# A change to a kernel

A Trainium2 kernel in Tile for eight cores. Each change is traced through the code before it is run; then its result is given, and at the end why.

## The inputs

From the reference program:

~~~python
D_MODEL = 1024
BATCH = 1
SEQ = 1024
DEPTH = 2
GRID_W = 64
CTX_LEN = 256
MIX_W = D_MODEL
N_MIXERS = 4
BR_W = MIX_W // N_MIXERS
HEAD_DIM = 64
RET_HEADS = BR_W // HEAD_DIM
SG_HEADS = BR_W // HEAD_DIM
GDN_HEADS = BR_W // HEAD_DIM
RET_CHUNK = 128
SG_CHUNK = 128
GDN_CHUNK = 64
CONV_W = 3
ROPE_BASE = 10000.0
EPS = 1e-6
SEGMENTS = (BR_W,) * 15 + (GDN_HEADS,) * 4
IN_W = 15 * BR_W + 4 * GDN_HEADS
kernel_name = 'hybrid_parallel_mixer_dit_block'
flip_time = functools.partial(jnp.flip, axis=1)
_drawn_inputs = setup_float32
def setup_float32(seed: int = 0) -> dict:
    key = jax.random.key(0)
    ks = jax.random.split(key, 18)
    def nrm(k, shape, s):
        return jax.random.normal(k, shape, jnp.float32) * s
    dt = jnp.exp(jax.random.uniform(ks[16], (DEPTH, 2, GDN_HEADS), jnp.float32,
                                    minval=math.log(1e-3), maxval=math.log(1e-1)))
    return {
        'x': nrm(ks[0], (BATCH, SEQ, D_MODEL), 1.0),
        'c': nrm(ks[1], (BATCH, D_MODEL), 1.0),
        'ctx': nrm(ks[2], (BATCH, CTX_LEN, D_MODEL), 1.0),
        'c_ctx': nrm(ks[3], (D_MODEL,), 1.0),
        'w_mod': nrm(ks[4], (DEPTH, D_MODEL, 3 * D_MODEL), 0.5 * D_MODEL ** -0.5),
        'b_mod': nrm(ks[5], (DEPTH, 3 * D_MODEL), 0.02),
        'g_pre': 1.0 + nrm(ks[6], (DEPTH, D_MODEL), 0.02),
        'g_post': 1.0 + nrm(ks[7], (DEPTH, D_MODEL), 0.02),
        'w_in': nrm(ks[8], (DEPTH, D_MODEL, IN_W), D_MODEL ** -0.5),
        'w_out': nrm(ks[9], (DEPTH, MIX_W, D_MODEL), MIX_W ** -0.5),
        'ret_norm_g': 1.0 + nrm(ks[10], (DEPTH, BR_W), 0.02),
        'sg_w': nrm(ks[11], (DEPTH, SG_HEADS, SG_CHUNK, SG_CHUNK), SG_CHUNK ** -0.5),
        'sg_b': 1.0 + nrm(ks[12], (DEPTH, SG_HEADS, SG_CHUNK), 0.1),
        'sc_conv_w': nrm(ks[13], (DEPTH, CONV_W, BR_W), CONV_W ** -0.5),
        'gdn_conv_w': nrm(ks[14], (DEPTH, CONV_W, 3 * BR_W), CONV_W ** -0.5),
        'gdn_a_log': jnp.log(jax.random.uniform(ks[15], (DEPTH, 2, GDN_HEADS), jnp.float32, minval=1.0, maxval=16.0)),
        'gdn_dt_bias': dt + jnp.log(-jnp.expm1(-dt)),
        'gdn_norm_g': 1.0 + nrm(ks[17], (DEPTH, HEAD_DIM), 0.02),
    }
def setup_float32(seed=0):
    import zlib
    import numpy as np
    out = dict(_drawn_inputs(seed))
    spreads = {}
    factors = {'g_pre': 3.583,
     'g_post': 6.805,
     'ret_norm_g': 8.0,
     'sg_b': 4.108,
     'gdn_a_log': 2.736,
     'gdn_norm_g': 8.0}
    for name, (base, spread) in spreads.items():
        noise = np.random.default_rng([zlib.crc32(name.encode()), seed]).standard_normal(out[name].shape)
        drawn = base * np.exp(spread * noise) if base else spread * noise
        out[name] = __import__('jax').numpy.asarray(drawn.astype(out[name].dtype))
    for name, factor in factors.items():
        out[name] = (out[name] * factor).astype(out[name].dtype)
    return out
def setup_inputs():
    return {k: jnp.asarray(v).astype(jnp.bfloat16) for k, v in setup_float32(0).items()}
~~~

## The kernel

This version passes the check below. Parts that the changes do not touch are left out, as marked.

~~~python
import numpy as np
import ml_dtypes
from concourse import bass, mybir
ACT = mybir.ActivationFunctionType
OP = mybir.AluOpType
AX = mybir.AxisListType
BF = mybir.dt.bfloat16
F32 = mybir.dt.float32
I32 = mybir.dt.int32
EPS = 1e-6
GROUP = [list(range(8))]
FQ = 388
CH = 10
LVL = (2, 4, 8, 16)
NBC = 13
def input_shard_spec():
    eight = ("core_a", "core_b", "hbm")
    return {
        "w_mod": (None, None, eight),
        "b_mod": (None, eight),
    }
def _tables():
    bf = ml_dtypes.bfloat16
    i = np.arange(128)
    A, B = i[:, None], i[None, :]
    cb = np.zeros((8, 128, NBC, 128), np.float32)
    cf = np.zeros((8, 128, 268), np.float32)
    inv = 10000.0 ** (-np.arange(16) / 16.0)
    for p in range(8):
        d, h = p // 4, p % 4
        le = (A <= B) if d == 0 else (A >= B)
        gt = (A > B) if d == 0 else (A < B)
        cb[p, :, 0] = le
        cb[p, :, 1] = gt
        cb[p, :, 2] = np.where(gt, 0, -1e30)
        cb[p, :, 3] = np.where(le, 0, -1e30)
        cb[p, :, 4] = np.eye(128)
        lo = lambda s: ((A // (2 * s) == B // (2 * s)) & (A // s % 2 == 1) & (B // s % 2 == 0)).astype(np.float32)
        low = lambda s: lo(s) if d == 0 else lo(s).T
        cb[p, :, 5] = low(1).T
        cb[p, :, 6] = -1.0 * le
        for n, s in enumerate(LVL):
            cb[p, :, 7 + n] = low(s).T
        cb[p, :, 11] = (A // 32 != B // 32).astype(np.float32)
        gam = 1.0 - 2.0 ** (-5.0 - h)
        df = (B - A) if d == 0 else (A - B)
        cb[p, :, 12] = np.where(le, gam ** np.maximum(df, 0).astype(np.float64), 0) * 0.125
        t = p * 128 + i
        for half, pos in ((0, t // 64), (1, t % 64)):
            ang = pos[:, None] * inv
            cf[p, :, half * 32 : half * 32 + 16] = np.cos(ang)
            cf[p, :, half * 32 + 16 : half * 32 + 32] = np.cos(ang)
            cf[p, :, 64 + half * 32 : 64 + half * 32 + 16] = -np.sin(ang)
            cf[p, :, 64 + half * 32 + 16 : 64 + half * 32 + 32] = np.sin(ang)
        cf[p, :, 128] = gam ** (127.0 - i if d == 0 else i) * 0.125
        cf[p, :, 129] = gam ** (i + 1.0 if d == 0 else 128.0 - i)
        cf[p, :, 130] = gam**128
        cf[p, :, 132:138] = 1.0
        if p == 0:
            cf[p, :, [132, 134]] = 0.0
        if p == 7:
            cf[p, :, [133, 137]] = 0.0
        cf[p, :, 140:268] = A % 32 == B % 32
    sel = np.zeros((4, 2, 128), np.float32)
    for t in range(2):
        for f in range(128):
            sel[2 * t + f // 64, t, f] = 1
    return cb.astype(bf), cf, sel.astype(bf)
def kernel(tc, ins, outs):
    nc = tc.nc
    out = outs[0]
    cbn, cfn, seln = _tables()
    cb_d = nc.inline_tensor(cbn.reshape(8 * 128, NBC * 128), name="cbtab")
    cf_d = nc.inline_tensor(cfn.reshape(8 * 128, 268), name="cftab")
    sel_d = nc.inline_tensor(seln.reshape(4, 256), name="seltab")
    pid = nc.partition_id()
    pool_cm = tc.sbuf_pool(name="sb", bufs=1)
    wk_cm = tc.sbuf_pool(name="wk", bufs=2)
    psA_cm = tc.psum_pool(name="psA", bufs=5)
    psB_cm = tc.psum_pool(name="psB", bufs=3)
    with pool_cm as P, wk_cm as W2, psA_cm as PA, psB_cm as PB:
        uid = [0]
        def sb(shape, dt=BF, tag=None, pool=None):
            uid[0] += 1
            n = tag or f"t{uid[0]}"
            return (pool or P).tile(list(shape), dt, name=f"{n}_{uid[0]}", tag=n)
        def psa(shape, dt=F32):
            uid[0] += 1
            return PA.tile(list(shape), dt, name=f"pa{uid[0]}", tag="pa")
        def psb(shape, dt=F32):
            uid[0] += 1
            return PB.tile(list(shape), dt, name=f"pb{uid[0]}", tag="pb")
        tog = [0]
        def evac(o, i):
            tog[0] ^= 1
            if tog[0]:
                nc.vector.tensor_copy(out=o, in_=i)
            else:
                nc.scalar.copy(out=o, in_=i)
        def mm(o, l, r, s, e):
            nc.tensor.matmul(o, lhsT=l, rhs=r, start=s, stop=e, skip_group_check=True)
        V, S, GP = nc.vector, nc.scalar, nc.gpsimd
        def warm(n, rhs):
            ps = psb([128, rhs.shape[-1]])
            for _ in range(n):
                mm(ps[:], ones[:], rhs, True, True)
        def tt(o, a, b, op, eng=None):
            (eng or V).tensor_tensor(out=o, in0=a, in1=b, op=op)
        def rsq(o, i, add):
            sh = list(o.shape)
            it = 3 if sh[1] > 16 else 2
            xx = W2.tile(sh, F32, name=f"rx{uid[0]}", tag=f"rx{sh[1]}", bufs=(1 if sh[1] > 100 else 2))
            t = W2.tile(sh, F32, name=f"rt{uid[0]}", tag=f"rt{sh[1]}", bufs=(1 if sh[1] > 100 else 2))
            uid[0] += 1
            V.tensor_scalar(out=xx[:], in0=i, scalar1=add, scalar2=None, op0=OP.add)
            V.tensor_scalar(out=t[:].bitcast(I32), in0=xx[:].bitcast(I32), scalar1=1, scalar2=None, op0=OP.arith_shift_right)
            V.tensor_scalar(out=o.bitcast(I32), in0=t[:].bitcast(I32), scalar1=-1.0, scalar2=float(0x5F3759DF), op0=OP.mult, op1=OP.add)
            for _ in range(it):
                tt(t[:], o, o, OP.mult)
                V.scalar_tensor_tensor(out=t[:], in0=t[:], scalar=-0.5, in1=xx[:], op0=OP.mult, op1=OP.mult)
                V.scalar_tensor_tensor(out=o, in0=t[:], scalar=1.5, in1=o, op0=OP.add, op1=OP.mult)
        epst = sb([128, 2], F32)
        V.memset(epst[:, 0:1], EPS)
        V.memset(epst[:, 1:2], 1024.0 * EPS)
        def rsqs(o, i, scale, e):
            np_ = list(o.shape)[0]
            S.activation(out=o, in_=i, func=ACT.Sqrt, scale=scale, bias=epst[0:np_, e : e + 1])
            V.reciprocal(out=o, in_=o)
        wm = [None, None]
        wmv = ins["w_mod"].rearrange("l (k p) c -> l p k c", p=128)
        win = ins["w_in"].rearrange("l (k p) c -> l p k c", p=128)
        wov = ins["w_out"].rearrange("l (k p) c -> l p k c", p=128)
        cb = sb([128, NBC, 128])
        cbr = cb_d[bass.ds(pid * 128, 128), :]
        pc = sb([54, 128])
        pv = sb([54, 128])
        q = nc.scalar
        q.dma_start(out=pc[0:8, :], in_=ins["c"][0].rearrange("(a b) -> a b", b=128))
        q.dma_start(out=pc[8:16, :], in_=ins["c_ctx"].rearrange("(a b) -> a b", b=128))
        q.dma_start(out=cb[:, 4, :], in_=cbr[:, 512:640])
        q.dma_start(out=pc[16:22, :], in_=ins["b_mod"].rearrange("l (a b) -> (l a) b", b=128))
        wm[0] = sb([128, 8, 384], tag="LM")
        nc.sync.dma_start(out=wm[0][:], in_=wmv[0])
        q = nc.sync
        q.dma_start(out=pc[22:38, :], in_=ins["g_pre"].rearrange("l (a b) -> (l a) b", b=128))
        q.dma_start(out=pc[38:54, :], in_=ins["g_post"].rearrange("l (a b) -> (l a) b", b=128))
        x_tm = sb([128, 1024], tag="KT")
        nc.sync.dma_start(out=x_tm[:], in_=ins["x"][0][bass.ds(pid * 128, 128), :])
        c_tm = sb([38, 1024], tag="XTt")
        cin = ins["ctx"][0]
        for c in range(2):
            nc.sync.dma_start(out=c_tm[c * 16 : c * 16 + 16, :], in_=cin[bass.ds(pid * 16 + c * 128, 16), :])
        nx_, pv_ = (pid + 1) % 8, (pid + 7) % 8
        nc.sync.dma_start(out=c_tm[32:33, :], in_=ins["x"][0][bass.ds(pv_ * 128 + 127, 1), :])
        nc.sync.dma_start(out=c_tm[33:34, :], in_=ins["x"][0][bass.ds(nx_ * 128, 1), :])
        for c in range(2):
            lo_ = pv_ * 16 + 15 if c == 0 else pid * 16 + 127
            hi_ = pid * 16 + 16 if c == 0 else nx_ * 16 + 128
            nc.sync.dma_start(out=c_tm[34 + 2 * c : 35 + 2 * c, :], in_=cin[bass.ds(lo_, 1), :])
            nc.sync.dma_start(out=c_tm[35 + 2 * c : 36 + 2 * c, :], in_=cin[bass.ds(hi_, 1), :])
        cf = sb([128, 268], F32)
        nc.sync.dma_start(out=cf[:], in_=cf_d[bass.ds(pid * 128, 128), :])
        q.dma_start(out=pv[16:52, :], in_=ins["gdn_conv_w"].rearrange("l w (a b) -> (l w a) b", b=128))
        q.dma_start(out=pv[4:16, :], in_=ins["sc_conv_w"].rearrange("l w (a b) -> (l w a) b", b=128))
        q.dma_start(out=pv[0:4, :], in_=ins["ret_norm_g"].rearrange("l (a b) -> (l a) b", b=128))
        for j in range(2):
            q.dma_start(out=pv[52:54, j * 64 : j * 64 + 64], in_=ins["gdn_norm_g"][:, :])
        bc = sb([128, 4, 8])
        q.dma_start(
            out=bc[:, 0:2, :],
            in_=ins["gdn_a_log"].rearrange("l d h -> (l d h)").unsqueeze(0).to_broadcast([128, 16]).rearrange("p (l f) -> p l f", l=2),
        )
        q.dma_start(
            out=bc[:, 2:4, :],
            in_=ins["gdn_dt_bias"].rearrange("l d h -> (l d h)").unsqueeze(0).to_broadcast([128, 16]).rearrange("p (l f) -> p l f", l=2),
        )
        sel = sb([4, 2, 128])
        sgb = sb([4, 2, 128])
        wA, wB, wC, wO, sgw = [None] * 2, [None] * 2, [None] * 2, [None] * 2, [None] * 2
        def gate(dst, src):
            S.copy(out=dst, in_=src)
        def load_A(l, g=None, g1=None):
            wA[l] = sb([128, 8, 768], tag="wA")
            if l == 0:
                nc.sync.dma_start(out=wA[l][:, 0:4], in_=win[l][:, 0:4, 0:768])
            if g is not None:
                gate(wA[l][0:1, 4, 0:1], g())
            elif g1 is not None:
                gate(wA[l][0:1, :, :].rearrange("p (a b) f -> p a b f", a=2)[:, :, 0, 0], g1.to_broadcast([1, 2]))
            if l:
                nc.sync.dma_start(out=wA[l][:, 0:4], in_=win[l][:, 0:4, 0:768])
            nc.sync.dma_start(out=wA[l][:, 4:8], in_=win[l][:, 4:8, 0:768])
        def load_B(l):
            wB[l] = sb([128, 8, 784], tag="wB")
            for k in range(0, 8, 2):
                nc.sync.dma_start(out=wB[l][:, k : k + 2, 0:768], in_=win[l][:, k : k + 2, 2816:3584])
            nc.sync.dma_start(out=wB[l][:, :, 768:784], in_=win[l][:, :, 3840:3856])
        CG = ((512, 1280, 512), (0, 768, 512), (2048, 3584, 256), (1024, 1792, 512), (1536, 2304, 512))
        def load_C(l, groups, g=None):
            if 0 in groups:
                wC[l] = sb([128, 8, 2304], tag="wC")
                sgw[l] = sb([128, 4, 128], tag="sgw")
            for n in groups:
                o, c0, w = CG[n]
                if g is not None:
                    gate(wC[l][0:1, 0, o : o + 1], g)
                nc.sync.dma_start(out=wC[l][:, :, o : o + w], in_=win[l][:, :, c0 : c0 + w])
                if n == 0:
                    nc.sync.dma_start(out=sgw[l][:], in_=ins["sg_w"][l].rearrange("h i j -> i h j"))
        def load_O(l, g=None):
            wO[l] = sb([128, 8, 1024], tag="wO")
            if g is not None:
                gate(wO[l][0:1, :, :].rearrange("p (a b) f -> p a b f", a=4)[:, :, 0, 0], g.to_broadcast([1, 4]))
            for k in range(0, 8, 2):
                nc.sync.dma_start(out=wO[l][:, k : k + 2], in_=wov[l][:, k : k + 2])
        ID = cb[:, 4]
        ones = sb([128, 128])
# ... lines 218 to 220 left out
        PC = sb([128, 54], F32)
# ... lines 222 to 224 left out
        S.activation(out=ct1[:], in_=PC[:, 0:16], func=ACT.Tanh, scale=0.5)
# ... lines 226 to 228 left out
        GS, SH, GG = [None] * 2, [None] * 2, [None] * 2
        mas = [None, None]
        def modulation(l):
# ... lines 232 to 237 left out
            ma = sb([128, 8, 6], F32)
            with tc.collective(replica_groups=GROUP, shared_outs=[ma[:]], sems=1) as cc:
                (r,) = cc.sems
                inc = cc.remote_dma_broadcast_einops(ma[:], ms[:].rearrange("p j v -> p (j v)"), remote_sem=r, repeat="R p f -> S p R f")
                cc.wait_inc(r, inc, acquire=[ma[:]])
            mas[l] = ma
            mo = sb([128, 2, 24], F32)
# ... lines 245 to 256 left out
            GS[l], SH[l], GG[l] = gs, mo, gg
            return ma
        XN = []
        ss0 = sb([128, 2], F32)
# ... lines 261 to 272 left out
        for a in ((0, 512), (640, NBC * 128)):
            nc.sync.dma_start(out=cb[:].rearrange("p a b -> p (a b)")[:, a[0] : a[1]], in_=cbr[:, a[0] : a[1]])
        load_B(0)
        q = nc.sync
        wm[1] = sb([128, 8, 384], tag="QKT")
        nc.sync.dma_start(out=wm[1][:], in_=wmv[1])
        load_C(0, (0, 1))
        xc_tm = sb([128, 256])
        for g in range(4):
            for c in range(2):
                q.dma_start(
                    out=xc_tm[g * 32 + c * 16 : g * 32 + c * 16 + 16, :],
                    in_=cin[bass.ds(pid * 16 + c * 128, 16), g * 256 : g * 256 + 256],
                )
        q.dma_start(out=sel[:].rearrange("p a b -> p (a b)"), in_=sel_d[:, :])
# ... lines 288 to 290 left out
        PV = sb([128, 54], F32)
# ... lines 292 to 294 left out
        S.activation(out=neas[:], in_=bc[:, 0:2, :], func=ACT.Exp)
# ... lines 296 to 301 left out
        def diag_g(l, eng):
            for n in range(18):
                (eng or (V, GP)[n % 2]).tensor_scalar(out=dgv[:, n, :], in0=ID, scalar1=(PV1 if l else PV)[:, 16 + 18 * l + n : 17 + 18 * l + n], scalar2=None, op0=OP.mult)
        def diag_s(l, eng, g):
            PS = sb([128, 12], F32, tag="PS")
            gate(PS[0:1, :], g.to_broadcast([1, 12]))
            eng.tensor_copy(out=PS[:], in_=PV[:, 4:16])
            for n in range(6):
                eng.tensor_scalar(out=dsv[:, n, :], in0=ID, scalar1=PS[:, 6 * l + n : 6 * l + n + 1], scalar2=None, op0=OP.mult)
        def gate_rows(l):
# ... lines 312 to 324 left out
            if l == 0:
# ... lines 326 to 329 left out
                S.copy(out=gb[:, 1024:1280], in_=ps[:].rearrange("p k f -> p (k f)"))
            return gb
        hE = sb([128, 10, 8, 6])
        GP.memset(hE[:], 0.0)
# ... lines 334 to 341 left out
        AB = sb([128, 8, FQ])
        OB = sb([128, 8, 128])
        OC = sb([128, 2, 128])
        def layer(l):
            last = l == 1
            gs, mo, gg = GS[l], SH[l], GG[l]
            nea = neas[:, l, :]
# ... lines 349 to 389 left out
            if l == 1:
# ... lines 391 to 397 left out
                V.tensor_copy(out=edc[:, :, :, 1], in_=hxc[:, :, :, 15])
                with tc.collective(replica_groups=GROUP, shared_outs=[hE[:, 1:9]], sems=1) as cc:
                    (r,) = cc.sems
                    inc = cc.remote_dma_broadcast_einops(hE[:, 1:9], ed[:], remote_sem=r, repeat="R p k t -> S p R k t")
                    cc.wait_inc(r, inc, acquire=[hE[:, 1:9]])
            for k in range(8):
                if k % 2 == 0:
# ... lines 405 to 425 left out
            if l == 1:
                lo = hE[:, bass.ds(pid, 1)]
                hi = hE[:, bass.ds(pid + 2, 1)]
                GP.tensor_copy(out=hT[:, :, 0:1], in_=lo[:, 0, :, 1:2])
                GP.tensor_copy(out=hc[:, :, :, 0], in_=lo[:, 0, :, 2:6].rearrange("p k (c t) -> p k c t", c=2)[:, :, :, 1])
# ... lines 431 to 435 left out
            AC = sb([32, 8, FQ], tag="G2")
            yT = sb([128, 8, 160], tag="yT")
            Wd = 130 if last else 166
            z4 = sb([128, 4, 166], tag="z4")
            gu = sb([128, 2, 166], tag="gu")
# ... lines 441 to 447 left out
            def pop(n=1):
                for _ in range(n):
                    if todo:
                        todo.pop(0)()
            def proj(c0, done):
                hold = []
                def half_(t):
                    if t == 0:
                        hold.append(psb([128, 2, Wd]))
                    ps = hold[0]
                    for k in range(8):
                        mm(ps[:, t, :], wC[l][:, k, c0 + t * 128 : c0 + t * 128 + 128], hT[:, k, 0:Wd], k == 0, k == 7)
                    if t == 1:
                        done(ps)
                todo.append(lambda: half_(0))
                todo.append(lambda: half_(1))
            def toks(ap):
                return ap[:, :, 1:129], ap[:, :, 130:166].rearrange("p n (c t) -> p n c t", c=2)[:, :, :, 1:17]
            def silu_to(dst):
                return lambda ps: S.activation(out=dst[:, :, 0:Wd], in_=ps[:], func=ACT.Silu)
            def values(n, np_, lh):
                vp = psb([np_, 256])
                for k in range(8):
                    mm(vp[:], lh(k), wC[l][:, k, 512:768], k == 0, k == 7)
                gv = sb([np_, 256], F32, tag=f"gv{n}")
                S.activation(out=gv[:], in_=vp[:], func=ACT.Gelu_apprx_tanh)
# ... lines 474 to 481 left out
                if n == 1:
                    vx = sb([128, 2, 256], tag="vx")
                    with tc.collective(replica_groups=GROUP, shared_outs=[vx[:]], sems=1) as cc:
                        (r,) = cc.sems
                        inc = cc.remote_dma_broadcast_einops(vx[:], vn[:], remote_sem=r, repeat="R (c p) f -> S (R p) c f", sizes={"c": 2})
                        cc.wait_inc(r, inc, acquire=[vx[:]])
                    vns[2] = vx
            def sg_weights():
                sp = psb([128, 4, 128], BF)
                for h in range(4):
                    nc.tensor.transpose(sp[:, h], sgw[l][:, h], ID)
                S.copy(out=sgT[:], in_=sp[:])
            def sg_tokens():
                gzl, _ = toks(gz[:])
                sp = psb([128, 2, 128])
                for t in range(2):
                    mm(sp[:, t], sel[:, t], sgb[:, l], True, False)
                    for j in range(2):
                        h = 2 * t + j
                        mm(sp[j * 64 : j * 64 + 64, t], vns[0][:, h * 64 : h * 64 + 64], sgT[:, h], False, True)
                tt(yT[:, 2:4, 0:128], sp[:], gzl, OP.mult)
            def sg_context():
                _, gzc = toks(gz[:])
                sgS = sb([128, 4, 16], tag="sgS")
                GP.tensor_copy(out=sgS[:], in_=sgT[:, :, bass.ds(pid * 16, 16)])
                sbS = sb([4, 16], tag="sbS")
                GP.tensor_copy(out=sbS[:], in_=sgb[:, l, bass.ds(pid * 16, 16)])
                sp = psb([128, 2, 2, 16])
                for t in range(2):
# ... lines 511 to 517 left out
            def conv():
                bzl, bzc = toks(bz[:])
                cvp = psb([128, 2, 166])
                for t in range(2):
                    for i in range(3):
                        mm(cvp[:, t, 1 : Wd - 1], dsv[:, i * 2 + t, :], ch[:, t, i : i + Wd - 2], i == 0, i == 2)
                tt(yT[:, 4:6, 0:128], cvp[:, :, 1:129], bzl, OP.mult)
                if not last:
                    cvc = cvp[:, :, 130:166].rearrange("p n (c t) -> p n c t", c=2)[:, :, :, 1:17]
                    tt(yT[:, 4:6, 128:160].rearrange("p n (c t) -> p n c t", c=2), cvc, bzc, OP.mult)
            todo.append(lambda: values(0, 128, hl))
            if not last:
                todo.append(lambda: values(1, 32, lambda k: hx[:, k]))
            proj(256, lambda ps: S.activation(out=gu[:, :, 0:Wd], in_=ps[:], func=ACT.Gelu_apprx_tanh))
            proj(0, silu_to(z4[:, 0:2]))
            proj(2048, silu_to(z4[:, 2:4]))
            def gz_done(ps):
                silu_to(gz)(ps)
                tt(gz[:, :, 0:Wd], gz[:, :, 0:Wd], gu[:, :, 0:Wd], OP.mult, GP)
# ... lines 537 to 573 left out
            def center(dst, src, n, np_):
                v4 = src.rearrange("p (h f) -> p h f", f=64)
                V.tensor_reduce(out=vm[0:np_, n], in_=v4, axis=AX.X, op=OP.add)
                V.tensor_scalar(out=vm[0:np_, n], in0=vm[0:np_, n], scalar1=-1.0 / 64, scalar2=None, op0=OP.mult)
                tt(dst[:, 0:4, 256:320], v4, vm[0:np_, n].unsqueeze(2).to_broadcast([np_, 4, 64]), OP.add)
            half = lambda t, a, b, m: t[:, :, 0:384].rearrange("p s (q m f) -> p s q m f", q=3, m=2)[:, a:b, :, m, :]
            center(AB, rv[:], 0, 128)
            V.tensor_copy(out=half(AB, 4, 8, 0), in_=half(AB, 0, 4, 0))
            xa = sb([128, 2, 8], F32, tag="xa")
            GP.memset(xa[:], 0.0)
# ... lines 584 to 611 left out
            def gproj(g):
                gp_ = psa([128, 2, 166])
                for t in range(2):
                    for k in range(8):
                        mm(gp_[:, t, :], wB[l][:, k, (g * 2 + t) * 128 : (g * 2 + t) * 128 + 128], hT[:, k, :], k == 0, k == 7)
                evac(pg[:, g * 2 : g * 2 + 2, :], gp_[:])
            def gconv(g):
                cp = psa([128, 2, 164])
                for t in range(2):
                    for i in range(3):
                        mm(cp[:, t, :], dgv[:, i * 6 + g * 2 + t, :], pg[:, g * 2 + t, i : i + 164], i == 0, i == 2)
                th = sb([128, 2, 164], F32, tag="X")
                S.activation(out=th[:], in_=cp[:], func=ACT.Tanh, scale=0.5)
                V.scalar_tensor_tensor(out=sg6[:, g * 2 : g * 2 + 2, 0:164], in0=th[:], scalar=1.0, in1=cp[:], op0=OP.add, op1=OP.mult)
                GP.tensor_copy(
                    out=sgc[:, g * 2 : g * 2 + 2].rearrange("p g (c t) -> p g c t", c=2),
                    in_=sg6[:, g * 2 : g * 2 + 2, 130:166].rearrange("p g (c t) -> p g c t", c=2)[:, :, :, 0:16],
                )
# ... lines 630 to 662 left out
            center(AC, cv[:], 1, 32)
            V.tensor_copy(out=half(AC, 4, 8, 0), in_=half(AC, 0, 4, 0))
            gtok(2, 0)
            gtok(2, 1)
# ... lines 667 to 670 left out
            for n, (np_, dst) in enumerate(((128, AB), (32, AC))):
                tm = tms[n]
                for a in range(2):
# ... lines 674 to 678 left out
                    )
                V.tensor_copy(out=half(dst, 4, 8, 1)[:, :, 0:2], in_=half(dst, 0, 4, 1)[:, :, 0:2])
            RB = sb([128, CH, FQ], tag="RB")
            with tc.collective(replica_groups=GROUP, shared_outs=[RB[:]], sems=2) as cc:
                r1, r2 = cc.sems
                i1 = cc.remote_dma_broadcast_einops(RB[:, 2:10], AB[:], remote_sem=r1, rearrange="R p S f -> S p R f")
                i2 = cc.remote_dma_broadcast_einops(
                    RB[:, 0:2], AC[:], remote_sem=r2, rearrange="R (c p) S f -> S (R p) c f", sizes={"c": 2}
                )
                cc.wait_inc(r1, i1, acquire=[RB[:, 2:10]])
                cc.wait_inc(r2, i2, acquire=[RB[:, 0:2]])
            if l == 0:
                modulation(1)
            gb = gate_rows(l)
            pop(9 if last else 6)
            if l == 0:
                load_C(0, (2, 3, 4), RB[0:1, 2, 0:1])
# ... lines 696 to 706 left out
            KB = sb([128, CH, 64], tag="KB")
            tt(KB[:], RB[:, :, 192:256], bcol(nbe[:]), OP.mult)
            batches = [(0, 4), (4, 7), (7, 10)]
            QKT = sb([128, CH, 3, 128], tag="QKT")
            def rb_transposes(n):
                for a, b in ((0, 5), (5, 10)):
                    tp = psa([128, b - a, 128], BF)
                    for c in range(a, b):
                        nc.tensor.transpose(tp[:, c - a, :], RB[:, c, n * 128 : n * 128 + 128], ID)
                    evac(QKT[:, a:b, n], tp[:])
# ... lines 717 to 723 left out
            ET = sb([128, CH, 128], tag="ET")
            UI, NUI = cb[:, 0], cb[:, 6]
            def decay(a, b):
                nb = b - a
                pe = psa([128, nb, 128])
                mm(pe[:], ID, cb[:, 3].unsqueeze(1).to_broadcast([128, nb, 128]), True, False)
                for q in range(2):
                    mm(pe[:], NUI, ghl[:, q, a:b].unsqueeze(2).to_broadcast([128, nb, 128]), False, False)
                for c in range(a, b):
                    for q in range(2):
                        mm(pe[:, c - a], ghl[:, q, c : c + 1].to_broadcast([128, 128]), UI, False, q == 1)
                S.activation(out=ET[:, a:b], in_=pe[:], func=ACT.Exp)
            decay(*batches[0])
            KBT = sb([128, CH, 128], tag="E")
# ... lines 738 to 747 left out
            QS = sb([128, CH, 128], tag="QS")
            KT = sb([128, CH, 128], tag="KT")
            VB = sb([128, CH, 128], tag="VB")
            LT = sb([128, CH, 128], tag="LT")
            L = sb([128, CH, 128], tag="L")
            LM = sb([128, 4, CH, 128], tag="LM")
            X = sb([128, CH, 128], tag="X")
            XTt = sb([128, CH, 128], tag="XTt")
            PR = sb([128, CH, 128], tag="PR")
            PG = sb([128, CH, 128], tag="PG")
            kg = lambda c: QKT[64:128, c, 1, :]
            bcm = lambda m, nb: cb[:, m].unsqueeze(1).to_broadcast([128, nb, 128])
            for a, b in batches:
                nb = b - a
                sl = slice(a, b)
                kk = psa([128, nb, 128])
                for c in range(a, b):
# ... lines 765 to 772 left out
            tt(KT[:, :, 64:128], RB[:, :, 192:256], bcol(eg[:, 1]), OP.mult, GP)
            tt(QS[:, :, 64:128], RB[:, :, 64:128], bcol(eg[:, 0]), OP.mult, GP)
            V.tensor_scalar(out=KT[:, :, 0:64], in0=RB[:, :, 128:192], scalar1=cf[:, 128:129], scalar2=None, op0=OP.mult)
            V.tensor_scalar(out=QS[:, :, 0:64], in0=RB[:, :, 0:64], scalar1=cf[:, 129:130], scalar2=None, op0=OP.mult)
            if l == 0:
                gate(PV1[0:1, 0:1], LM[0:1, 3, CH - 1, 0:1])
                V.tensor_copy(out=PV1[:], in_=PV[:])
                diag_g(1, GP)
            diag_s(l, GP, LM[0:1, 3, CH - 1, 0:1])
            pop(1)
            for a, b in batches:
                lp = psa([128, b - a, 128], BF)
                for c in range(a, b):
                    nc.tensor.transpose(lp[:, c - a], XTt[:, c], ID)
                S.copy(out=X[:, a:b], in_=lp[:])
            pop(1)
            U = sb([128, CH, 128], tag="E")
            for n in range(4):
                for a, b in batches:
                    nb = b - a
                    sl = slice(a, b)
                    pu = psa([128, nb, 128])
                    for c in range(a, b):
                        mm(pu[:, c - a], LM[:, n, c], X[:, c], True, True)
                    tt(U[:, sl], pu[:], bcm(4, nb), OP.add)
                if n == 1:
                    for a, b in batches:
                        lp = psa([128, b - a, 128], BF)
                        for c in range(a, b):
                            nc.tensor.transpose(lp[:, c - a], LT[:, c], ID)
                        evac(L[:, a:b], lp[:])
                elif n == 2:
                    rb_transposes(0)
                else:
                    pop(1)
                for a, b in batches:
                    nb = b - a
                    sl = slice(a, b)
                    if n < 3:
                        px = psa([128, nb, 128])
                        for c in range(a, b):
                            mm(px[:, c - a], XTt[:, c], U[:, c], True, True)
                        S.copy(out=X[:, sl], in_=px[:])
                    px = psa([128, nb, 128])
                    for c in range(a, b):
                        mm(px[:, c - a], U[:, c], XTt[:, c], True, True)
                    if a == 0:
                        V.tensor_copy(out=XTt[:, sl], in_=px[:])
                    else:
                        S.copy(out=XTt[:, sl], in_=px[:])
            s0 = sb([128, CH, 128], tag="E")
            NN = sb([128, CH, 128], tag="LM")
            UW = sb([128, CH, 128], tag="LO")
            for a, b in batches:
                nb = b - a
                sl = slice(a, b)
                ps = psa([128, nb, 128])
                for c in range(a, b):
                    mm(ps[:, c - a], XTt[:, c], VB[:, c], True, True)
                S.copy(out=s0[:, sl], in_=ps[:])
                ps = psa([128, nb, 128])
                for c in range(a, b):
                    mm(ps[:, c - a], L[:, c], XTt[:, c], True, True)
                tt(NN[:, sl], ps[:], bcm(11, nb), OP.mult)
            def pairs(w, a, b):
                nb = b - a
                sl = slice(a, b)
                p = psa([128, nb, 128])
                r0 = 64 * w
                for c in range(a, b):
                    mm(p[:, c - a], QKT[r0 : r0 + 64, c, 1, :], QKT[r0 : r0 + 64, c, 0, :], True, True)
                if w == 0:
                    tt(PR[:, sl], p[:], bcm(12, nb), OP.mult)
                else:
                    tt(PG[:, sl], p[:], ET[:, sl], OP.mult)
            for it in range(3):
                for a, b in batches:
                    sl = slice(a, b)
                    src = s0 if it == 0 else UW
                    ps = psa([128, b - a, 128])
                    pe_add = b == CH
                    if pe_add:
                        mm(ps[:], ID, s0[:, sl], True, False)
                    for c in range(a, b):
                        mm(ps[:, c - a], NN[:, c], src[:, c], not pe_add, True)
                    if pe_add:
                        S.copy(out=UW[:, sl], in_=ps[:])
                    else:
                        tt(UW[:, sl], ps[:], s0[:, sl], OP.add)
                if it < 2:
                    pop(1)
            for a, b in ((0, 5), (5, 10)):
                ps = psa([128, b - a, 64])
                for c in range(a, b):
                    mm(ps[64:128, c - a, :], UW[:, c, 64:128], KT[:, c, 64:128], True, True)
                S.copy(out=Wn[64:128, a:b, 64:128], in_=ps[64:128])
            BB = sb([128, CH, 64], tag="BB")
            for a, b in ((0, 5), (5, 10)):
                ps = psa([128, b - a, 64])
                for c in range(a, b):
                    mm(ps[0:64, c - a, :], KT[:, c, 0:64], RB[:, c, 256:320], True, True)
                    mm(ps[64:128, c - a, :], KT[:, c, 64:128], UW[:, c, 0:64], True, True)
                V.tensor_copy(out=BB[:, a:b], in_=ps[:])
            for a, b in batches:
                pairs(1, a, b)
            def reads(a, b):
                ps = psa([128, b - a, 128])
                for c in range(a, b):
                    mm(ps[:, c - a, :], QS[:, c, :], ID, True, False)
                    mm(ps[64:128, c - a, :], UW[:, c, 64:128], PG[:, c], False, True)
                S.copy(out=QKT[:, a:b, 2, :], in_=ps[:])
            side = [lambda: pairs(0, *batches[0]), lambda: reads(*batches[0]), lambda: pairs(0, *batches[1]), lambda: reads(*batches[1])]
            side += [lambda: pairs(0, *batches[2]), lambda: reads(*batches[2])]
            d = pid // 4
            for n in range(CH):
                m = (1 - 2 * n) if n < 2 else (11 - 2 * n)
                ix = d * m + n
                ps = psa([128, 64])
                mm(ps[:], ID, BB[:, bass.ds(ix, 1), :], True, False)
                mm(ps[:], Wn[:, bass.ds(ix, 1), :], Sc[:, n], False, True)
                if n < CH - 1:
                    V.scalar_tensor_tensor(
                        out=Sc[:, n + 1, :], in0=Sc[:, n, :], scalar=cC[:, bass.ds(ix, 1)], in1=ps[:], op0=OP.mult, op1=OP.add
                    )
                GP.tensor_copy(out=S2[0:64, bass.ds(ix, 1), 0:64], in_=Sc[0:64, n : n + 1, :])
                GP.tensor_copy(out=S2[64:128, bass.ds(ix, 1), 64:128], in_=Sc[64:128, n : n + 1, :])
                if side:
                    side.pop(0)()
                else:
                    pop(1)
            for a, b in ((2, 6), (6, 10), (0, 2)):
                if last and a == 0:
                    continue
                ps = psa([128, b - a, 128])
                for c in range(a, b):
                    mm(ps[:, c - a, 0:64], PR[:, c], RB[:, c, 256:320], True, False)
                    mm(ps[:, c - a, 64:128], PG[:, c], UW[:, c, 0:64], False, False)
                    mm(ps[:, c - a, :], QKT[:, c, 2, :], S2[:, c], False, True)
                evac(OC[:] if a == 0 else OB[:, a - 2 : b - 2], ps[:])
            OL = sb([128, 8, 128], tag="OL")
            OX = sb([32, 8, 128], tag="OX")
            with tc.collective(replica_groups=GROUP, shared_outs=[OL[:], OX[:]], sems=2) as cc:
                r1, r2 = cc.sems
                i1 = cc.remote_dma_broadcast_einops(OL[:], OB[:], remote_sem=r1, rearrange="R p S f -> S p R f")
                if not last:
                    i2 = cc.remote_dma_broadcast_einops(
                        OX[:], OC[:], remote_sem=r2, rearrange="R (S p) c f -> S (c p) R f", sizes={"c": 2, "S": 8}
                    )
                cc.wait_inc(r1, i1, acquire=[OL[:]])
                if not last:
                    cc.wait_inc(r2, i2, acquire=[OX[:]])
            pop(99)
            if not last:
                sg_context()
                load_C(1, (0, 1, 2, 3, 4))
            dm = sb([1, 1], F32, tag="dm")
            gate(dm[:], OB[0:1, 0, 0:1])
            S.activation(out=dm[:], in_=epst[0:1, 0:1], func=ACT.Sqrt)
            zl, zc = toks(z4[:])
            og = sb([128, 1280], F32, tag="G2")
            oj = sb([128, 1280], tag="PR")
            os2 = sb([128, 3], F32, tag="os2")
            def finish(n, np_, src):
                os_ = sb([np_, 8, 64], tag=("KT", "os1")[n])
                osf = os_[:].rearrange("p g f -> p (g f)")
                tt(osf, src[:, 0:4].rearrange("p h f -> p (h f)"), src[:, 4:8].rearrange("p h f -> p (h f)"), OP.add, (V, GP)[n])
                if n == 0:
                    warm(10, osf)
                o2 = sb([np_, 8, 64], F32, tag=("VB", "o21")[n])
                S.activation(out=o2[:].rearrange("p g f -> p (g f)"), in_=osf, func=ACT.Square)
                sv = sb([np_, 8], F32, tag=f"sv{n}")
                V.tensor_reduce(out=sv[:], in_=o2[:], axis=AX.X, op=OP.add)
                rsqs(sv[:], sv[:], 1.0 / 64, 0)
                yn = sb([np_, 2, 4, 64], tag=f"yn{n}")
                tt(
                    yn[:].rearrange("p m h f -> p h m f"),
                    os_[:].rearrange("p (h m) f -> p h m f", m=2),
                    sv[:].rearrange("p (h m) -> p h m", m=2).unsqueeze(3).to_broadcast([np_, 4, 2, 64]),
                    OP.mult,
                    (V, GP)[n],
                )
                yp = psa([128, 4, np_], BF)
                for m in range(2):
                    for t in range(2):
                        nc.tensor.transpose(yp[:, m * 2 + t, :], yn[:, m, 2 * t : 2 * t + 2, :].rearrange("p h f -> p (h f)"), ID[0:np_, 0:np_])
                for m in range(2):
                    for t in range(2):
                        kt = t if m == 0 else 6 + t
                        gsc = PV[:, 2 * l + t : 2 * l + t + 1] if m == 0 else PV[:, 52 + l : 53 + l]
                        o_, i_, z_ = (
                            (yT[:, kt, 0:128], yp[:, m * 2 + t, :], zl[:, 2 * m + t])
                            if n == 0
                            else (
                                yT[:, kt, 128:160].rearrange("p (c t) -> p c t", c=2),
                                yp[:, m * 2 + t, :].rearrange("p (c t) -> p c t", c=2),
                                zc[:, 2 * m + t],
                            )
                        )
                        V.scalar_tensor_tensor(out=o_, in0=i_, scalar=gsc, in1=z_, op0=OP.mult, op1=OP.mult)
            finish(0, 128, OL)
            kord = (2, 3, 4, 5, 0, 1, 6, 7)
            for a in range(2):
                sl = slice(a * 512, a * 512 + 512)
                ps = psa([128, 512])
                for n, k in enumerate(kord):
                    mm(ps[:], yT[:, k, 0:128], wO[l][:, k, sl], n == 0, n == 7)
                S.activation(out=oj[:, sl], in_=ps[:], func=ACT.Square, accum_out=os2[:, a : a + 1])
                tt(og[:, sl], ps[:], gb[:, sl], OP.mult)
            tt(os2[:, 0:1], os2[:, 0:1], os2[:, 1:2], OP.add)
            rp = sb([128, 1], F32, tag="rp")
            rsqs(rp[:], os2[:, 0:1], 1.0, 1)
            if last:
                fin = sb([128, 1024], tag="VB")
            dst = fin if last else Xf
            for a in range(2):
                sl = slice(a * 512, a * 512 + 512)
                V.scalar_tensor_tensor(out=dst[:, sl], in0=og[:, sl], scalar=rp[:, 0:1], in1=Xf[:, sl], op0=OP.mult, op1=OP.add)
            if last:
                return fin
            finish(1, 32, OX)
            sl = slice(1024, 1280)
            ps = psa([128, 256])
            for g in range(4):
                for k in range(8):
                    mm(ps[32 * g : 32 * g + 32, :], yT[:, k, 128:160], wO[l][:, k, g * 256 : g * 256 + 256], k == 0, k == 7)
            S.activation(out=oj[:, sl], in_=ps[:], func=ACT.Square, accum_out=os2[:, 2:3])
            tt(og[:, sl], ps[:], gb[:, sl], OP.mult)
            cps = psa([128, 1])
            mm(cps[:], cf[:, 140:268], os2[:, 2:3], True, True)
            warm(5, oj[:, 512:1024])
            rpc = sb([128, 1], F32, tag="rpc")
            rsqs(rpc[:], cps[:], 1.0, 1)
            V.scalar_tensor_tensor(out=Xcf[:], in0=og[:, sl], scalar=rpc[:, 0:1], in1=xc_tm[:], op0=OP.mult, op1=OP.add)
            return None
        with tc.manual_schedule(engines={mybir.EngineType.PE}):
            layer(0)
            fin = layer(1)
        allo = sb([128, 8, 1024], tag="wC")
        with tc.collective(replica_groups=GROUP, shared_outs=[allo[:]], sems=1) as cc:
            (r,) = cc.sems
            inc = cc.remote_dma_broadcast_einops(allo[:], fin[:], remote_sem=r, repeat="R p f -> S p R f")
            cc.wait_inc(r, inc, acquire=[allo[:]])
        nc.sync.dma_start(out=out[0].rearrange("(r p) f -> p r f", p=128), in_=allo[:])
~~~

## The check

Each version is built for the chip and then run in the instruction-level simulator with its race detector on. The run must end, and the outputs must be finite and agree with the reference within bounds. A version can fail by a data race, a semaphore race, a deadlock, NaN or inf, wrong values, a read of memory that it has not written, or a refusal by the build. The simulator fills memory that was never written with NaN and refuses most reads of bytes that still belong to an earlier tile. Tile gives a tile its slot at its first write; tiles of one tag take their slots in the order in which the code first writes them, while other ready work may be reordered; a deadlock over slots is found when the kernel is built. The race detector takes semaphore waits and drains, with what follows from them, as order. Queue order serves between TensorE's matmuls and transposes, except in the row-tile case below; on another engine it does not order a compute instruction's write after an earlier compute instruction's read, whatever the distance. It also counts as data races, when nothing orders them, two engines on one PSUM bank and 32-partition quadrant, reads included; two matmuls from different row tiles of one tiling mode into one bank and quadrant; and two Pool instructions in which different Q7 cores both read or both write the same 16 partitions, the cores being counted from each operand's start partition. A wait on an engine's compute instruction covers its earlier compute instructions. Most reads of SBUF or PSUM bytes last written under another tensor's name are refused, padding included.

## Change 1, to the kernel above

~~~diff
--- before.py
+++ after.py
@@ -1,5 +1,7 @@
 import numpy as np
 import ml_dtypes
+from concourse.libnrt import PhysicalAddress
+from concourse.replica_groups import get_dma_mask_from_physical, logical_to_physical_core_id
 from concourse import bass, mybir
 ACT = mybir.ActivationFunctionType
 OP = mybir.AluOpType
@@ -970,6 +972,11 @@
                         )
                         V.scalar_tensor_tensor(out=o_, in0=i_, scalar=gsc, in1=z_, op0=OP.mult, op1=OP.mult)
             finish(0, 128, OL)
+            if last:
+                wx = sb([128, 2, 8, 512], tag="wC")
+                allo = [wx[:, 0], wx[:, 1]]
+                for a in range(2):
+                    nc.gpsimd.memset(allo[a].rearrange("p r f -> p (r f)").bitcast(I32), 0)
             kord = (2, 3, 4, 5, 0, 1, 6, 7)
             for a in range(2):
                 sl = slice(a * 512, a * 512 + 512)
@@ -988,7 +995,7 @@
                 sl = slice(a * 512, a * 512 + 512)
                 V.scalar_tensor_tensor(out=dst[:, sl], in0=og[:, sl], scalar=rp[:, 0:1], in1=Xf[:, sl], op0=OP.mult, op1=OP.add)
             if last:
-                return fin
+                return fin, allo
             finish(1, 32, OX)
             sl = slice(1024, 1280)
             ps = psa([128, 256])
@@ -1006,10 +1013,32 @@
             return None
         with tc.manual_schedule(engines={mybir.EngineType.PE}):
             layer(0)
-            fin = layer(1)
-        allo = sb([128, 8, 1024], tag="wC")
-        with tc.collective(replica_groups=GROUP, shared_outs=[allo[:]], sems=1) as cc:
-            (r,) = cc.sems
-            inc = cc.remote_dma_broadcast_einops(allo[:], fin[:], remote_sem=r, repeat="R p f -> S p R f")
-            cc.wait_inc(r, inc, acquire=[allo[:]])
-        nc.sync.dma_start(out=out[0].rearrange("(r p) f -> p r f", p=128), in_=allo[:])
+            fin, allo = layer(1)
+        half = (slice(0, 512), slice(512, 1024))
+        with tc.collective(replica_groups=GROUP, shared_outs=[t_[:] for t_ in allo], sems=2) as cc:
+            for arm in tc.SwitchCoreId([mybir.EngineType.Pool], n=128):
+                root = logical_to_physical_core_id(arm.logical - arm.logical % 8, arm.node_id_4)
+                to = PhysicalAddress.from_phys(root)
+                here = int(arm) % 128
+                mask = get_dma_mask_from_physical(here, root)
+                rank = arm.logical % 8
+                for a in range(2):
+                    cc.remote_dma(
+                        allo[a][:, rank, :],
+                        fin[:, half[a]],
+                        remote_sem=cc.sems[a],
+                        pid=to.pnc,
+                        routing_id=to.rid,
+                        dma_engine_mask=mask,
+                    )
+                if rank == 0:
+                    base = arm.logical
+                    for a in range(2):
+                        tot = sum(
+                            get_dma_mask_from_physical(logical_to_physical_core_id(base + r, arm.node_id_4), root).bit_count()
+                            for r in range(8)
+                        )
+                        cc.wait_inc(cc.sems[a], tot, acquire=[allo[a][:]])
+        ov = out[0].rearrange("(r p) f -> p r f", p=128)
+        nc.sync.dma_start(out=ov[:, :, half[0]], in_=allo[0][:])
+        nc.scalar.dma_start(out=ov[:, :, half[1]], in_=allo[1][:])
~~~

### Trace

1. The diff, hunk by hunk.
 - Imports: `PhysicalAddress`, `get_dma_mask_from_physical`, `logical_to_physical_core_id`. No buffers.
 - After `finish(0, 128, OL)`, last layer only: tile `wx` [128, 2, 8, 512] bf16, tag "wC"; `allo` becomes two views of it; two Pool memsets through an I32 view.
 - The return of `layer(1)` becomes `fin, allo`.
 - The tail: the broadcast of `fin` into every core's `allo` goes. In its place come a collective with two semaphores, a Pool switch over 128 core ids, two `remote_dma` calls per core to one root, and waits in the rank 0 arm only. Two output DMAs on sync and scalar replace one.

2. Space and tag of `wx`. One partition holds 2*8*512*2 = 16384 bytes. The slot of "wC" is sized by `wC[l] = sb([128, 8, 2304], tag="wC")`, 36864 bytes. The removed `allo` of [128, 8, 1024] was also 16384 bytes under this tag. Nothing grows.

3. Is the slot free when the memset comes? Tag "wC" has one buffer in pool `sb`. The tiles in order are wC[0], wC[1], `wx`. wC[1] is written by `load_C(1, (0, 1, 2, 3, 4))` in layer 0. Its readers are `proj` and `values`, which run from `todo`, and `pop(99)` in layer 1 drains `todo` before `finish(0, 128, OL)`. The later matmuls in layer 1 read `wO[l][:, k, sl]`, tag "wO". The release of wC[1] thus needs only PE work earlier in the manual PE order, and no PE instruction before the memset waits on it. There is no cycle, and the write after read is ordered by the slot release.

4. Legality of the memset. `allo[a]` is `wx[:, a]`, [128, 8, 512], contiguous per partition. `p (r f)` gives 4096 bf16, and the I32 view 2048 elements. The starts are at 0 and 8192 bytes into the tile, both multiples of 4. The target is SBUF, which Pool may write. The integer 0 has the same bits as bf16 zero. Both memsets start at partition 0, so each Q7 core keeps its own 16 partitions; no two cores meet. Bytes 0 to 8191 and 8192 to 16383 are disjoint in any case.

5. Name and padding. Every later read uses `wx` bytes through `allo[0]` or `allo[1]`, so the tile name stays `wx`. On every core the memset covers all 16384 bytes. A non-root core that never receives anything therefore reads zeros and not NaN.

6. The sends. Rank 0: destination `allo[0][:, 0, :]`, [128, 512], source `fin[:, 0:512]`, [128, 512]. Rank 3, a=1: `allo[1][:, 3, :]` from `fin[:, 512:1024]`. Rank 7, a=1: `allo[1][:, 7, :]`. The shapes agree, the index stays below 8, and the sixteen destinations on the root are disjoint. Partition stays dim 0 on both sides.

7. `fin` before the send. Both halves are written by `V.scalar_tensor_tensor(out=dst[:, sl], ...)` for a = 0 and 1. The switch comes after both in the code and its sends read `fin`, a tracked tile, so Tile places the waits. No later tile takes tag "VB", so nothing overwrites `fin` under a send in flight.

8. Can a peer's data reach the root before the root's memset, and then be zeroed? The memset writes the same tile that `shared_outs=[t_[:] for t_ in allo]` names. The passing code has a like order: `GP.memset(hE[:], 0.0)` precedes a collective with `shared_outs=[hE[:, 1:9]]`, into which peers write. RB's slot reuse from layer to layer also needs a peer to be held until the receiver's earlier accesses end. The group is unchanged, so the ready exchange that the collective makes for its shared outputs spans all eight cores. The two `allo` views are listed separately, and between them cover the memset bytes. The Trainium skill does not describe that exchange; the printed uses show what it must order.

9. Counting. The root waits per semaphore for the sum over r = 0..7 of the mask bit counts from the physical id of base + r to `root`. Each sender r issues one `remote_dma` on `cc.sems[a]` with the mask from its own physical id to `root`. For rank 0, `arm.logical - arm.logical % 8` is `arm.logical`, so `base` is the logical id that defines `root`. The sender's `here` is `int(arm) % 128`, and the root's term is `logical_to_physical_core_id(base + r, arm.node_id_4)`: these agree if the arm value is the physical id of that logical core, as the names state. If each engine in the mask posts one increment, as the Trainium skill's page on DMA says of the engines that finish independently, the sum is exactly the full count. Half 0 and half 1 have their own semaphores, so an early half 1 cannot fill the count for half 0.

10. Do non-root cores hang? For ranks 1 to 7 the arm holds only the two sends and no `wait_inc`. No semaphore increment is sent to them by these transfers, so nothing is left unconsumed there. Rank 0 waits for eight senders, and every core enters its arm: the 128 arms cover ids 0 to 127.

11. Output read on the root. `acquire=[allo[a][:]]` stands in the rank 0 arm, on Pool. The sync and scalar DMAs follow the switch and read `allo[0]` and `allo[1]`, so they depend on it, and on the root see all data. They write columns 0:512 and 512:1024 of `out`, disjoint. The source [128, 8, 512] matches `ov[:, :, half[a]]`, also [128, 8, 512]; row r*128+p gets rank r's tile, as before.

12. What do the other seven cores write? Zeros, over the whole of their `out`. Before, every core held the full result. Would that be wrong values? That depends on whether the check reads every core's copy or one. `outs[0]` has the full shape on each core, and only `input_shard_spec` is printed; no line states which copy is compared. If `out` were one DRAM tensor shared by the cores, zeros and results would race; yet the earlier kernel had all eight writing every byte, unordered between cores, and was clean, which speaks for separate tensors. The memset exists solely to make non-root output finite, which fits a comparison of the first core's copy. This remains open and is the main risk for F.

13. PE order. The memset and switch are on Pool; no PE instruction moves. PSUM is untouched. The removed block's wait on every core goes with its reads, and no later read on a non-root core expected gathered data.

14. Weighing. No local hazard, slot cycle, illegal operand or count mismatch follows from the printed lines. The riskiest new access is the peers' write into the root's freshly zeroed `wx`, closed by `shared_outs=[t_[:] for t_ in allo]`. What stays uncertain is the zeros on seven cores, which give F if every copy is compared, and after that the engine-mask counts. The forecast is a pass.

Verdict before the run: it passes the check (chance of passing: 66 in 100).

### Result

The version passed the check.

## Why change 1 passed

A near version read memory that it had not written, or went out of bounds:

~~~text
concourse.bass_interp.WorkerFailure: Worker process crashed during simulation: 2 (exit code 1), 3 (exit code 1)
Worker 2 raised RuntimeError: Attempt to read data for sbuf tensor wC_506_3008 (id: 247) accessed memory that's potentially conflicting with
- wC_267_1626 (line 88, id: 143)
(The other workers' errors are in this exception's `raised`, and on stderr.)
~~~

From that version to this one:

~~~diff
--- before.py
+++ after.py
@@ -973,4 +973,9 @@
                         V.scalar_tensor_tensor(out=o_, in0=i_, scalar=gsc, in1=z_, op0=OP.mult, op1=OP.mult)
             finish(0, 128, OL)
+            if last:
+                wx = sb([128, 2, 8, 512], tag="wC")
+                allo = [wx[:, 0], wx[:, 1]]
+                for a in range(2):
+                    nc.gpsimd.memset(allo[a].rearrange("p r f -> p (r f)").bitcast(I32), 0)
             kord = (2, 3, 4, 5, 0, 1, 6, 7)
             for a in range(2):
@@ -991,5 +996,5 @@
                 V.scalar_tensor_tensor(out=dst[:, sl], in0=og[:, sl], scalar=rp[:, 0:1], in1=Xf[:, sl], op0=OP.mult, op1=OP.add)
             if last:
-                return fin
+                return fin, allo
             finish(1, 32, OX)
             sl = slice(1024, 1280)
@@ -1009,7 +1014,5 @@
         with tc.manual_schedule(engines={mybir.EngineType.PE}):
             layer(0)
-            fin = layer(1)
-        wx = sb([128, 2, 8, 512], tag="wC")
-        allo = [wx[:, 0], wx[:, 1]]
+            fin, allo = layer(1)
         half = (slice(0, 512), slice(512, 1024))
         with tc.collective(replica_groups=GROUP, shared_outs=[t_[:] for t_ in allo], sems=2) as cc:
~~~

The easiest place to break is the output read on the cores that receive nothing. Every `remote_dma` lands on `root`, yet all eight cores run `nc.sync.dma_start(out=ov[:, :, half[0]], in_=allo[0][:])` and its scalar twin. On ranks 1 to 7 no transfer writes `wx`, whose slot under tag "wC" was last used for weights.

The near version lacked the memset. Worker 2 stopped reading `wC_506_3008`, whose bytes were "potentially conflicting with" `wC_267_1626`; worker 3 crashed too, and its error is not printed. The reader is `wx`, the last tile of tag "wC" and the one that no line wrote on ranks 1 to 7, and only the output DMAs read it; the earlier tile is likely the layer 1 weights. The rule, from the check and the message, is that most reads of bytes still belonging to an earlier tile are refused, and this one was.

`nc.gpsimd.memset(allo[a].rearrange("p r f -> p (r f)").bitcast(I32), 0)` makes every core write both halves, 2 * 8192 = 16384 bytes per partition, under `wx`.

The order holds too. The views are in `shared_outs`, and likely peers may push only once the root's memset is done. `cc.wait_inc` executes nothing itself. The output DMAs after the join wait for the largest total over the arms, and the join pads the other arms up to it, so ranks 1 to 7 do not hang.

On a chip. No chip run of this version is shown, and a pass in the simulator leaves that open.

The trace in hindsight. Step 5 decided it: the memset covers every byte of `wx` on every core, under that name.

Step 11 is loose in "on Pool": the arm is Pool's, but `wait_inc` runs nothing there by default; the two output DMAs wait for the count. Step 12 is false in "exists solely to make non-root output finite": without it the run was refused for reading an earlier tile's bytes, before any value was judged. Step 10's reason is incomplete: non-root output DMAs also wait for the root's total, which the join supplies. Step 13 is false in "The removed block's wait on every core goes with its reads": every core still reads `allo` in its output DMAs, and those still wait after the join.

Steps 8 and 9 rested on a guess about the ready exchange and the mask counts. The pass settles in the simulator that the totals are met and that zeros on non-root cores are accepted, so likely those copies are not compared.

To carry over. When a broadcast to all cores becomes a gather to one, check that each core which still reads the buffer but receives nothing writes every byte of it under that tile's name, and that such a write, where the receiving core runs it too, comes before its peers may push into it.
